# A change to a kernel

A Trainium2 kernel in raw Bass. Each change is traced through the code before it is run; then its result is given, and at the end why.

## The inputs

From the reference program:

~~~python
D_MODEL = 1024
BATCH = 1
SEQ = 512
DEPTH = 2
GRID_W = 64
CTX_LEN = 256
HEAD_DIM = 64
A_HEADS = 8
A_KV_HEADS = 2
B_HEADS = 8
WIN_R = 8
WIN_C = 16
C_HEADS = 4
C_DK = 128
C_DV = 128
CONV_K = 5
CHUNK = 64
Q_BLOCK = 128
D_FF = 4 * D_MODEL
N_BRANCH = 3
ROPE_BASE = 10000.0
EPS = 1e-6
A_Q = A_HEADS * HEAD_DIM
A_KV = A_KV_HEADS * HEAD_DIM
B_W = B_HEADS * HEAD_DIM
C_K = C_HEADS * C_DK
C_V = C_HEADS * C_DV
BRANCH_W = A_Q
IN_SPLITS = (A_Q, A_KV, A_KV, B_W, B_W, B_W, 2 * C_K + C_V, C_V, 2 * C_HEADS, 2 * C_HEADS, N_BRANCH * D_MODEL)
IN_OFFSETS = [int(o) for o in np.cumsum(IN_SPLITS)[:-1]]
N_IN = sum(IN_SPLITS)
F32 = jnp.float32
kernel_name = 'hybrid_dit_gqa_natten_gdelta'
_drawn_inputs = setup_inputs
def setup_inputs(seed: int = 0) -> dict:
    key = jax.random.key(seed)
    ks = jax.random.split(key, 24)
    def nrm(k, shape, scale):
        return scale * jax.random.normal(k, shape, F32)
    def gain(k, shape):
        return 1.0 + 0.02 * jax.random.normal(k, shape, F32)
    dt = jnp.exp(jax.random.uniform(ks[10], (DEPTH, 2, C_HEADS), F32, math.log(1e-3), math.log(1e-1)))
    return {
        'x': nrm(ks[0], (BATCH, SEQ, D_MODEL), 1.0),
        'c': nrm(ks[1], (BATCH, D_MODEL), 1.0),
        'ctx': nrm(ks[2], (BATCH, CTX_LEN, D_MODEL), 1.0),
        'c_ctx': nrm(ks[3], (D_MODEL,), 1.0),
        'w_mod': nrm(ks[4], (DEPTH, D_MODEL, 6 * D_MODEL), 0.5 * D_MODEL ** -0.5),
        'b_mod': nrm(ks[5], (DEPTH, 6 * D_MODEL), 0.01),
        'norm_mix': gain(ks[6], (DEPTH, D_MODEL)),
        'w_in': nrm(ks[7], (DEPTH, D_MODEL, N_IN), D_MODEL ** -0.5),
        'q_norm_a': gain(ks[8], (DEPTH, HEAD_DIM)),
        'k_norm_a': gain(ks[9], (DEPTH, HEAD_DIM)),
        'rpb_b': nrm(ks[11], (DEPTH, B_HEADS, 2 * WIN_R - 1, 2 * WIN_C - 1), 0.1),
        'conv_c': nrm(ks[12], (DEPTH, CONV_K, 2 * C_K + C_V), CONV_K ** -0.5),
        'a_log_c': jnp.log(jax.random.uniform(ks[13], (DEPTH, 2, C_HEADS), F32, 1.0, 16.0)),
        'dt_bias_c': dt + jnp.log(-jnp.expm1(-dt)),
        'o_norm_c': gain(ks[14], (DEPTH, C_DV)),
        'w_branch': nrm(ks[15], (DEPTH, N_BRANCH, BRANCH_W, D_MODEL), BRANCH_W ** -0.5),
        'w_out': nrm(ks[16], (DEPTH, D_MODEL, D_MODEL), D_MODEL ** -0.5),
        'norm_ffn': gain(ks[17], (DEPTH, D_MODEL)),
        'w_ffn1': nrm(ks[18], (DEPTH, D_MODEL, D_FF), D_MODEL ** -0.5),
        'w_ffn2': nrm(ks[19], (DEPTH, D_FF, D_MODEL), D_FF ** -0.5),
        'norm_final': gain(ks[20], (D_MODEL,)),
    }
def setup_inputs(seed=0):
    import zlib
    import numpy as np
    out = dict(_drawn_inputs(seed))
    spreads = {}
    factors = {'b_mod': 2.698,
     'norm_mix': 8.0,
     'q_norm_a': 8.0,
     'k_norm_a': 8.0,
     'rpb_b': 23.861,
     'o_norm_c': 8.0,
     'norm_ffn': 4.414,
     'norm_final': 8.768}
    for name, (base, spread) in spreads.items():
        noise = np.random.default_rng([zlib.crc32(name.encode()), seed]).standard_normal(out[name].shape)
        drawn = base * np.exp(spread * noise) if base else spread * noise
        out[name] = jnp.asarray(drawn.astype(out[name].dtype))
    for name, factor in factors.items():
        out[name] = (out[name] * factor).astype(out[name].dtype)
    return out
~~~

## The kernel

This version passes the check below. Parts that the changes do not touch are left out, as marked.

~~~python
from contextlib import ExitStack
import numpy as np
import concourse.bass as bass
from concourse import mybir
F32 = mybir.dt.float32
F32R = mybir.dt.float32r
ALU = mybir.AluOpType
ACT = mybir.ActivationFunctionType
AX = mybir.AxisListType
P = 128
D = 1024
KC = D // P
LAT, CTX = 512, 256
TOK = LAT + CTX
TT, LT = TOK // P, LAT // P
DEPTH = 2
GRID_W, ROWS = 64, LAT // 64
HD = 64
A_H, A_KV, B_H, C_H = 8, 2, 8, 4
WIN_R, WIN_C = 8, 16
# ... lines 21 to 31 left out
HALF = P // 2
# ... lines 33 to 35 left out
C_ID, C_ONE, C_BLK, C_ROT, C_UI, C_LI, C_TRI, C_IDH, C_COS, C_SIN, C_MASK = (
# ... lines 37 to 39 left out
def constants():
    c = np.zeros((P, C_N), np.float32)
    i = np.arange(P)
    same = (i[:, None] // 64) == (i[None, :] // 64)
# ... lines 44 to 51 left out
    row, col = (i % HALF)[:, None], np.arange(HALF)[None, :]
# ... lines 53 to 57 left out
    pair = (i % HD) // 2
# ... lines 59 to 63 left out
    for pat, (q0, k0) in enumerate(((2, 1), (0, 0), (6, 4))):
        col = 8 * (q0 + half) + i % 8
        c0 = np.clip(col - WIN_C // 2, 0, GRID_W - WIN_C)
# ... lines 67 to 74 left out
    def mark(self, *key, by=1):
        self.n += by
        self.book[(self.name,) + key] = self.n
        return self.sem, by
    def at(self, *key):
        if self.book["final"]:
            return self.sem, self.book[(self.name,) + key]
        return self.sem, 1
def program(nc, a, out, x_store, skew, bias_rows, z_store, book):
    book["final"] = book.get("final", False)
    with ExitStack() as ctx:
# ... lines 86 to 93 left out
        gains = sb("gains", [P, 2, 2, KC, 2])
        small = sb("small", [P, 64])
        eps = sb("eps", [P, 2])
# ... lines 97 to 139 left out
        ident, ones, blk, rot = (cst[:, c:c + P] for c in (C_ID, C_ONE, C_BLK, C_ROT))
# ... lines 141 to 143 left out
        sq_n, rs_n, ht = r(N0, 2, TOK), r(N0 + 2 * TOK, TOK), r(N0 + 3 * TOK, 3, TOK)
        ftmp = r(N0, 2, TOK)
        xT = r(XT0, KC, TOK)
        fin_T = r(0, KC, TOK)
        qT, kT = r(0, 4, TOK), r(3072, 4, TOK)
        ktok, vtok, Otok = r(6144, TT, 512), r(9216, TT, 512), r(12288, TT, 512)
# ... lines 150 to 158 left out
        csq, crr = r(U0 + 4096, 2, TOK), r(U0 + 6144, 2, TOK)
# ... lines 160 to 181 left out
        tiles = ([4, 5, 0, 1, 2, 3], [5, 4, 3, 2, 1, 0])
# ... lines 183 to 190 left out
        def square_home(k):
            return sq_n[:, k // 6, :] if k in (0, 6) else ht[:, k % 3, :]
        def conv_cols(l, j):
            return TOK if l == 0 or j >= 4 else LAT
# ... lines 195 to 207 left out
        spilled, x_back = sig("spilled"), sig("x_back")
# ... lines 209 to 212 left out
        act_done, dve_done, pool_done, pe_done = sig("act_done"), sig("dve_done"), sig("pool_done"), sig("pe_done")
# ... lines 214 to 217 left out
        def take(pe, *key):
            n = turn["n"]
            turn["n"] += 1
            book[("ps",) + key] = n
            if n >= 4:
                pe.wait_ge(ps_free[n % 4], 2 * (n // 4))
            return PS[n % 4]
        def full(*key):
            n = book.get(("ps",) + key, 0) if book["final"] else 0
            return ps_full[n % 4], n // 4 + 1
        def filled(*key):
            return ps_full[book[("ps",) + key] % 4], 1
        def pair(*key):
            return PS[book.get(("ps",) + key, 0) % 4]
        def runs(n):
            return ((0, CUT), (CUT, TOK)) if n == TOK else ((0, n),)
        def landing(n):
# ... lines 235 to 240 stand in the diff
            n = book.get(("ps",) + key, 0) if book["final"] else 0
            return ps_free[n % 4], 2 * (n // 4 + 1)
        def read_first(*key):
            sem, n = read(*key)
# ... lines 245 to 256 left out
        def cols(w, l, c0, n=P, r0=0, rn=KC):
            return w[l, r0 * P:(r0 + rn) * P, c0:c0 + n].rearrange("(k p) n -> p k n", p=P)
        c_order = [4, 5, 6, 7, 8, 9, 10, 11, 0, 1, 2, 3]
# ... lines 260 to 330 left out
        def _(pe):
            turn["n"] = 0
            mm, tr = nc.tensor.matmul, nc.tensor.transpose
# ... lines 334 to 388 left out
            def turn_values(key, src, i, into):
                pe.wait_ge(*i)
                ps = take(pe, *key)
                for t in range(TT):
                    last = tr(ps[:, t * P:t * P + P], src[:, t * P:t * P + P], ident)
                last.then_inc(*filled(*key))
# ... lines 395 to 402 left out
            def attention(l):
# ... lines 404 to 406 left out
                for p in range(len(work) + 2):
                    if p < len(work):
# ... lines 409 to 428 left out
                        for c0, (n0, n1) in runs:
                            for u in range(2):
                                lo = HD * u
# ... lines 432 to 435 left out
                    if p >= 2:
# ... lines 437 to 449 left out
                        for b in range(nk):
                            for u in range(2):
                                c0 = HD * (hp // 2 if br == "A" else 2 * hp + u)
# ... lines 453 to 459 left out
                        last.then_inc(*pe_done.mark("O", l, p - 2))
                    if 1 <= p <= len(work):
                        br, hp, t = work[p - 1]
                        nk = key_tiles(br, t)
                        for u in range(2):
                            pe.wait_ge(*act_done.at("exp", l, p - 1, u))
                            for b in range(nk):
                                to = PS[2][:, 512 * u + P * b:512 * u + P * b + P] if b < 4 else \
                                    PS[3][:, 256 * u + P * (b - 4):256 * u + P * (b - 4) + P]
                                last = tr(to, prob[br][(p - 1) % 2][:, u, b * P:b * P + P], ident)
                            last.then_inc(*pe_done.mark("T", l, p - 1, u))
                pe.wait_ge(*dve_done.at("o", l, len(work) - 1))
            def halves(out, left, right):
                for h in range(C_H):
                    for lo in (0, HALF):
# ... lines 475 to 480 stand in the diff
                rows = [flat(rbuf[d])[lo:lo + HALF, :] for lo in (0, HALF)]
                for c, lo in enumerate((0, HALF)):
                    mm(ps[:, 512 * c:512 * c + 256], ones[lo:lo + HALF, :], rows[c], start=True, stop=True)
                for c, lo in enumerate((0, HALF)):
                    last = mm(ps[lo:lo + HALF, 256:512], ones[lo:lo + HALF, 0:HALF], rows[c], start=True, stop=True)
                last.then_inc(*filled("bc", l, s, d))
            def key_products(ps, right, l, s):
                for d in range(2):
                    for h in range(C_H):
                        for lo in (0, HALF):
                            c0, o = tiles[d][s] * P + lo, 512 * d + h * HALF
# ... lines 492 to 494 left out
            def delta_keys(l, s):
                key_products(take(pe, "G", l, s), kT, l, s).then_inc(*filled("G", l, s))
            def delta_queries(l, s):
                key_products(take(pe, "Q", l, s), qT, l, s).then_inc(*filled("Q", l, s))
            def delta_turned(l, s):
                ps = take(pe, "AT", l, s)
                for d in range(2):
# ... lines 502 to 515 stand in the diff
                    for t in range(TT):
                        pe.wait_ge(*x_in[t].at())
                        ps = take(pe, "x", t)
                        for k in range(KC):
                            last = tr(ps[:, k * P:k * P + P], r(S0 + 1024 * t, 1024)[:, k * P:k * P + P], ident)
                        last.then_inc(*filled("x", t))
                if l == 0:
                    def params(ll):
                        pe.wait_ge(*params_in.at(ll))
                        ps = take(pe, "params", ll)
                        tr(ps[:, 0:P], prow[:, :], ident).then_inc(*filled("params", ll))
# ... lines 527 to 532 left out
                    last.then_inc(*filled("ss", 0, "mix"))
# ... lines 534 to 536 left out
                        if cb < 3:
                            modulation(0, cb + 1)
                        modulation_columns(0, cb)
                else:
# ... lines 541 to 548 stand in the diff
                for p in range(2, 15):
                    if p < 12:
                        j = c_order[p]
                        project(("c", l, j), weights(pe, l, "c", j), conv_cols(l, j))
# ... lines 553 to 558 stand in the diff
                        for t in range(TT):
                            last = tr(ps[:, 16 * t:16 * t + 16], baT[0:16, t * P:t * P + P], ident[0:16, 0:16])
                        last.then_inc(*filled("ba", l))
                    if p == 6:
                        pe.wait_ge(*dve_done.at("g", l))
                        ps = take(pe, "gc", l)
                        sums = ps[:, 0:32 * TT].rearrange("p (t n) -> p t n", t=TT)
                        mm(sums[:, :, 0:4], cst[:, C_UI:C_UI + P], gt[:, :, 0:4], start=True, stop=True)
                        mm(sums[:, :, 4:8], cst[:, C_LI:C_LI + P], gt[:, :, 4:8], start=True, stop=True)
                        mm(sums[:, :, 8:16], blk, gt[:, :, :], start=True, stop=True)
                        for c in range(2):
# ... lines 570 to 587 stand in the diff
                delta_keys(l, 0)
                if want_out(l, tiles[0][0]):
                    delta_queries(l, 0)
                delta_turned(l, 0)
                for s in range(TT):
                    turned = None
                    for i in range(5):
                        for d in range(2):
# ... lines 596 to 601 left out
                            last.then_inc(*filled("pw", l, s, d, i))
                        for d in range(2):
# ... lines 604 to 606 left out
                            halves(take(pe, "X", l, s, d, i), dst, xbuf[d]).then_inc(*filled("X", l, s, d, i))
# ... lines 608 to 615 left out
                    for d in range(2):
# ... lines 617 to 619 left out
                        for h in range(C_H):
                            for c, lo in enumerate((0, HALF)):
                                c0 = 512 * c + h * HALF
# ... lines 623 to 628 left out
                    for c in range(2):
                        n = 2 * s + c
                        S = state[:, n % 2, :, :]
                        rows = [slice(HALF * cc, HALF * cc + HALF) for cc in (c, 1 - c)]
# ... lines 633 to 759 left out
        def attention_scalar(eng, l):
            work = att_pairs(l)
            def exps(p, u):
# ... lines 763 to 770 left out
                nc.scalar.activation(prob[br][p % 2][:, u, 0:n], score_ps(l, p)[u][:, 0:n], ACT.Exp,
                                     bias=stat[:, sl, 0:1], accum_out=stat[:, sl, 1:2])\
# ... lines 773 to 800 left out
        def _(sp):
# ... lines 802 to 807 left out
            for n, (l, name, i, kn, pieces, _) in enumerate(slots):
                if (l, name, i) == (0, "qa", 0):
                    sp.wait_ge(*full("z", 0, 3))
                    for m, (lm, im) in enumerate(late):
                        if m >= 2 * NSPL:
                            lb, ib = late[m - 2 * NSPL]
                            cb, kk = divmod(ib, 4)
                            sp.wait_ge(*(pe_done.at("mod", lb, cb, kk) if kk < 3 else full("mod", lb, cb)))
# ... lines 816 to 829 left out
            for t in range(LT):
                sp.wait_ge(*read("fin", t))
# ... lines 832 to 834 left out
        def _(act):
            A = nc.scalar.activation
            def square(l, which, ntok, k):
# ... lines 838 to 840 left out
                A(square_home(k)[:, 0:ntok], xT[:, k, 0:ntok], ACT.Square).then_inc(*act_done.mark("sq", l, which, k))
            def root_table():
                act.wait_ge(*dve_done.at("eps"))
                A(small[:, 62:63], eps[:, 0:1], ACT.Sqrt)
            def norm(l, which, ntok, first=0):
                if first == 0:
                    root_table()
                for k in range(first, KC):
                    square(l, which, ntok, k)
                if which == "ffn":
# ... lines 851 to 862 stand in the diff
                    act.wait_ge(*dve_done.at("gain", l, int(which == "ffn")))
                if which == "fin":
                    for k in FIN_POOL:
                        act.wait_ge(*pool_done.at("hx", l, which, k))
                        A(fin_T[:, k, 0:ntok], ht[:, k % 3, 0:ntok], ACT.Copy, scale=pcols[:, 0, k:k + 1])\
                            .then_inc(*act_done.mark("fin", k))
                    return
                w = int(which == "ffn")
                for k in range(KC):
                    if k % 2 == 0:
                        act.wait_ge(*dve_done.at("scaled", l, which, k))
# ... lines 874 to 876 left out
                    else:
                        act.wait_ge(*dve_done.at("scaled", l, which, k))
                        for t0, t1, c in spans(ntok):
                            A(ht[:, k % 3, t0:t1], ht[:, k % 3, t0:t1], ACT.Identity, scale=gains[:, l, w, k, c:c + 1],
                              bias=modcs[:, l, 24 * w + k, c:c + 1]).then_inc(*act_done.mark("aff", l, which, k))
                        act.wait_ge(*act_done.at("aff", l, which, k))
                        A(hh[:, k, 0:ntok], ht[:, k % 3, 0:ntok], ACT.Copy).then_inc(*act_done.mark("hhi", l, which, k))
            sent = [0]
            def high(l, name, i=0, ahead=2, cap=None):
                last = where[l, name, i][2] + ahead
                last = min(last, len(order) - 1 if cap is None else where[cap][2])
                while sent[0] <= last:
# ... lines 889 to 894 left out
                    A(slot_view(wh, n % NSPL, *slot), w, ACT.Copy).then_inc(*act_done.mark("whi", *slot))
# ... lines 896 to 911 left out
            for l in range(DEPTH):
# ... lines 913 to 931 left out
                for p in range(15):
                    if p < 12:
# ... lines 934 to 936 left out
                        if p >= 2:
                            act.wait_ge(*dve_done.at("conv", l, c_order[p - 2]))
                        ps = landed(conv_cols(l, j), "c", l, j)
                        if conv_cols(l, j) == LAT:
                            A(craw[:, j % 2, 2:2 + LAT], ps[:, 0:LAT], ACT.Copy).then_inc(*free("c", l, j))
                        else:
                            A(craw[:, j % 2, 2:2 + LAT], ps[:, 0:LAT], ACT.Copy).then_inc(*free("c", l, j, by=1))
                            A(craw[:, j % 2, LAT + 6:TOK + 6], ps[:, LAT:TOK], ACT.Copy).then_inc(*free("c", l, j, by=1))
# ... lines 945 to 954 left out
                    if p == 1:
                        act.wait_ge(*full("baT", l))
                        A(baT[0:16, :], landed(TOK, "baT", l)[0:16, :], ACT.Copy).then_inc(*free("baT", l))
                    if p == 2:
                        decays(l)
                    if 2 <= p < 14 and c_order[p - 2] < 8:
                        j = c_order[p - 2]
                        act.wait_ge(*act_done.at("silu", l, j))
                        if j not in (0, 1, 4, 5):
                            act.wait_ge(*full("css", l, j - 2))
# ... lines 965 to 976 stand in the diff
                        silu_gate(l, p - 12)
                silu_gate(l, 3)
                for m in range(4):
# ... lines 980 to 987 left out
                def delta_decays(l, s, d):
# ... lines 989 to 991 left out
                    A(flat(wbuf[d]), flat(wbuf[d]), ACT.Exp, scale=-1.0).then_inc(*act_done.mark("W", l, s, d))
# ... lines 993 to 1014 left out
                for s in range(TT):
# ... lines 1016 to 1030 left out
                    for c in range(2):
                        for d in range(2):
                            n, lo = 2 * s + c, 64 * (c if d == 0 else 1 - c)
# ... lines 1034 to 1063 left out
                for j in range(6):
                    n = TOK if j >= 4 else nt
                    act.wait_ge(*full("ass", l, j))
                    A(arr[:, 0:n], pair("ass", l, j)[:, 0:n], ACT.Sqrt, scale=1.0 if j < 4 else 1.0 / HD,
                      bias=eps[:, 1:2] if j < 4 else eps[:, 0:1])\
# ... lines 1069 to 1118 left out
                for j in range(FF // P):
# ... lines 1120 to 1128 left out
                    A(fh[:, j // GF % 2, j % GF, 0:nt], f, ACT.Copy).then_inc(*act_done.mark("fhi", l, j))
# ... lines 1130 to 1141 left out
            for t in range(LT):
                act.wait_ge(*full("fin", t))
                A(r(16384 + 1024 * t, 1024), pair("fin", t)[:, :], ACT.Copy).then_inc(*free("fin", t))
        @block.vector
        def _(dve):
            V = nc.vector
            def square_sum(l, which, ntok, k):
                dve.wait_ge(*act_done.at("sq", l, which, k))
                dve.wait_ge(*(dve_done.at("sum", l, which, k - 1) if k > 1 else act_done.at("sq", l, which, 0)))
# ... lines 1151 to 1166 stand in the diff
                            V.scalar_tensor_tensor(out=fin_T[:, k, 0:ntok], in0=xT[:, k, 0:ntok], scalar=pcols[:, 0, k:k + 1],
# ... lines 1168 to 1185 stand in the diff
                        dve.wait_ge(*act_done.at("hhi", l, which, m))
                        if m % 2 == 0:
                            for t0, t1, c in spans(ntok):
                                V.scalar_tensor_tensor(out=hl[:, m, t0:t1], in0=ht[:, m % 3, t0:t1],
                                                       scalar=modcs[:, l, 24 * w + m, c:c + 1],
                                                       in1=hh[:, m, t0:t1].bitcast(F32), op0=ALU.add, op1=ALU.subtract)\
# ... lines 1192 to 1195 left out
            def attention(l):
                work = att_pairs(l)
                for p in range(len(work) + 2):
                    if p < len(work):
                        br, hp, t = work[p]
                        n = key_tiles(br, t) * P
                        dve.wait_ge(*pe_done.at("S", l, p))
                        for u in range(2):
                            ps, sl = score_ps(l, p)[u], 2 * (p % 4) + u
                            if br == "B" and t < LT:
                                h = 2 * hp + u
                                dve.wait_ge(*pool_done.at("E", l, h))
                                V.tensor_tensor(ps[:, 0:256], ps[:, 0:256], ebias[:, h % 4, (1, 0, 0, 2)[t], :], ALU.add)\
                                    .then_inc(*dve_done.mark("bias", l, p, u))
                                dve.wait_ge(*dve_done.at("bias", l, p, u))
                            V.tensor_reduce(stat[:, sl, 0:1], ps[:, 0:n], AX.X, ALU.max, negate=True)\
                                .then_inc(*dve_done.mark("max", l, p, u))
                    if 1 <= p <= len(work):
                        sums = stat[:, 2 * ((p - 1) % 4):2 * ((p - 1) % 4) + 2, 1:2]
                        dve.wait_ge(*act_done.at("exp", l, p - 1, 1))
                        V.reciprocal(sums, sums).then_inc(*dve_done.mark("rsum", l, p - 1))
# ... lines 1217 to 1250 left out
            def norm_gain(l, w):
                dve.wait_ge(*read("modT", l, 6 * w + 3))
                V.scalar_tensor_tensor(out=gains[:, l, w, :, :], in0=modcs[:, l, 24 * w + 8:24 * w + 16, :], scalar=1.0,
                                       in1=along(pcols[:, l, R_MIX + 8 * w:R_MIX + 8 * w + 8], 2),
                                       op0=ALU.add, op1=ALU.mult).then_inc(*dve_done.mark("gain", l, w))
            V.memset(eps[:, 0:1], EPS)
            V.memset(eps[:, 1:2], HD * EPS).then_inc(*dve_done.mark("eps"))
            V.memset(ccol[:, :, :], 0.0).then_inc(*dve_done.mark("ccol0"))
            for l in range(DEPTH):
                nt = TOK if l == 0 else LAT
                pcol, modc = pcols[:, l, :], modcs[:, l, :, :]
                if l == 0:
                    def params(ll):
                        dve.wait_ge(*full("params", ll))
                        V.tensor_copy(pcols[:, ll, :], pair("params", ll)[:, 0:P]).then_inc(*free("params", ll))
                        dve.wait_ge(*read("params", ll))
                    for t in range(TT):
                        dve.wait_ge(*full("x", t))
                        V.tensor_copy(xT[:, :, t * P:t * P + P], pair("x", t)[:, :].rearrange("p (k n) -> p k n", k=KC))\
                            .then_inc(*free("x", t))
                    dve.wait_ge(*act_done.at("root0"))
                    V.reciprocal(small[:, 16:16 + TT], small[:, 8:8 + TT]).then_inc(*dve_done.mark("rs0"))
                    params(0)
                    for cb in range(4):
                        modulation(0, cb)
# ... lines 1276 to 1283 stand in the diff
                    V.tensor_tensor(gt[:, :, :], pair("ba", l)[:, 0:96].rearrange("p (t n) -> p t n", t=TT)[:, :, 8:16],
                                    abc[:, 1, :].unsqueeze(1).to_broadcast([P, TT, 8]), ALU.add)\
                        .then_inc(*free("ba", l, by=1))
                    dve.wait_ge(*read("ba", l))
                    V.scalar_tensor_tensor(out=gtmp[:, :, :], in0=gt[:, :, :], scalar=-1.0, in1=gt[:, :, :],
                                           op0=ALU.mult, op1=ALU.max).then_inc(*dve_done.mark("absa", l))
# ... lines 1290 to 1294 left out
                    dve.wait_ge(*act_done.at("expA", l))
                    dve.wait_ge(*dve_done.at("sp", l))
                    V.scalar_tensor_tensor(out=gt[:, :, :], in0=gt[:, :, :], scalar=-1.0,
                                           in1=abc[:, 0, :].unsqueeze(1).to_broadcast([P, TT, 8]),
# ... lines 1299 to 1308 stand in the diff
                        if p >= 2:
                            dve.wait_ge(*act_done.at("silu", l, c_order[p - 2]))
                        W = conv_cols(l, j) if conv_cols(l, j) == LAT else TOK + 4
                        for q in range(CONV):
                            tap = pcol[:, R_CONV + 12 * q + j:R_CONV + 12 * q + j + 1]
                            if q == 0:
                                ins = V.tensor_scalar(cacc[:, j % 2, 0:W], craw[:, j % 2, 0:W], tap, None, ALU.mult)
                            else:
                                dve.wait_ge(*dve_done.at("tap", l, j, q - 1))
                                ins = V.scalar_tensor_tensor(out=cacc[:, j % 2, 0:W], in0=craw[:, j % 2, q:q + W],
                                                             scalar=tap, in1=cacc[:, j % 2, 0:W], op0=ALU.mult, op1=ALU.add)
# ... lines 1320 to 1345 stand in the diff
                dve.wait_ge(*act_done.at("gex0", l))
                V.tensor_tensor(gex[:, :, 0, :], gex[:, :, 0, :], bg[:, :, 0:8], ALU.mult)\
                    .then_inc(*dve_done.mark("gb", l))
                seen = set()
# ... lines 1350 to 1356 left out
                def delta_keys(l, s, d):
# ... lines 1358 to 1363 left out
                    V.tensor_tensor(pbuf[d], pbuf[d], p2buf[d], ALU.mult).then_inc(*dve_done.mark("A", l, s, d))
# ... lines 1365 to 1376 left out
                for s in range(TT):
# ... lines 1378 to 1398 left out
                    for c in range(2):
# ... lines 1400 to 1410 left out
                        for d in range(2):
                            t, cc = tiles[d][s], (c if d == 0 else 1 - c)
                            if out_wanted:
                                lo = 64 * cc
# ... lines 1415 to 1528 left out
            V.tensor_copy(pcols[:, 0, 0:KC], pair("params", DEPTH)[:, 0:KC]).then_inc(*free("params", DEPTH))
            norm(DEPTH, "fin", LAT)
        @block.gpsimd
        def _(pool):
# ... lines 1533 to 1537 left out
            def params(l):
                if l:
                    pool.wait_ge(*full("params", l - 1))
                rows = lambda v: v.rearrange("(k p) -> k p", p=P)
                one = lambda v: v.rearrange("(a n) -> a n", a=1)
                if l == DEPTH:
                    return [(prow[0:KC, :], rows(a["norm_final"]))]
                out_ = [(prow[R_BMOD:R_BMOD + 48, :], rows(a["b_mod"][l])),
                        (prow[R_MIX:R_MIX + KC, :], rows(a["norm_mix"][l])),
                        (prow[R_FFN:R_FFN + KC, :], rows(a["norm_ffn"][l]))]
                for q in range(CONV):
                    out_.append((prow[R_CONV + 12 * q:R_CONV + 12 * q + 12, :], rows(crow[l, q])))
                out_.append((prow[R_ONORM:R_ONORM + 1, :], one(a["o_norm_c"][l])))
                for row, name in ((R_QN, "q_norm_a"), (R_KN, "k_norm_a")):
                    for u in range(2):
                        out_.append((prow[row:row + 1, u * HD:u * HD + HD], one(a[name][l])))
                out_.append((prow[R_FIN:R_FIN + 1, :], rows(a["norm_final"])[0:1, :]))
                return out_
            def load_params(l):
                for dst, src in params(l):
                    pool.dma_start(dst, src).then_inc(*params_in.mark(l, by=16))
            def split(l, name, i=0):
                w = raw_weights(pool, l, name, i)
                n = where[l, name, i][2]
                pool.wait_ge(*act_done.at("whi", l, name, i))
                G.tensor_tensor(slot_view(wl, n % NSPL, l, name, i), w,
# ... lines 1564 to 1570 stand in the diff
            load_params(0)
            for l in range(DEPTH):
                nt = TOK if l == 0 else LAT
                if l:
                    pool.wait_ge(*dve_done.at("g", l - 1))
                for u, name in enumerate(("a_log_c", "dt_bias_c")):
                    pool.dma_start(abc[:, u, :], a[name][l].rearrange("(a d) h -> a (d h)", a=1).to_broadcast([P, 8]))\
# ... lines 1578 to 1583 left out
                pool.wait_ge(*dve_done.at("scaled", l, "mix", KC - 1))
                pool.dma_start(x_store, R[:, XT0:RN]).then_inc(*spilled.mark(l, by=16))
# ... lines 1586 to 1589 left out
                pool.wait_ge(*spilled.at(l))
                if l == 0:
# ... lines 1592 to 1597 left out
                    for rr in range(8):
                        pool.dma_start(bias_rows[:, :, 8 * rr:8 * rr + 8, :, :].rearrange("l h c k e -> (l h) c (k e)"),
                                       skew[:, :, :, 7 - rr:15 - rr, :].rearrange("l h c k e -> (l h) c (k e)"))\
                            .then_inc(*skewed.mark("rows", by=16))
                def delta_masks(l, s, d):
                    t = tiles[d][s]
# ... lines 1604 to 1610 stand in the diff
                        .then_inc(*pool_done.mark("R", l, s, d))
                def delta_betas(l, s, d):
                    t = tiles[d][s]
                    if s:
                        pool.wait_ge(*full("X", l, s - 1, d, 4))
                    G.tensor_tensor(p2buf[d], over_heads(masks[m_strict[d]]), along(nbeta[:, t, 4 * d:4 * d + 4], HALF),
                                    ALU.mult).then_inc(*pool_done.mark("MB", l, s, d))
                def delta_queries(l, s, d):
                    t = tiles[d][s]
                    pool.wait_ge(*read("bc", l, s, d))
                    G.tensor_tensor(qdbuf[s % 2][d], qT[:, :, t * P:t * P + P].rearrange("p h (c n) -> p c h n", c=2),
                                    qdbuf[s % 2][d], ALU.mult).then_inc(*pool_done.mark("qd", l, s, d))
                    pool.wait_ge(*read("Q", l, s))
                    pool.wait_ge(*act_done.at("W", l, s, d))
                    G.tensor_tensor(aqbuf[d], aqbuf[d], wbuf[d], ALU.mult).then_inc(*pool_done.mark("QW", l, s, d))
# ... lines 1626 to 1628 left out
                def delta_keys(l, s, d):
                    t = tiles[d][s]
                    if s == 0:
                        pool.wait_ge(*read("vtok", l, 3))
                        pool.wait_ge(*read("ktok", l, 3))
# ... lines 1634 to 1640 left out
                    G.tensor_tensor(vbbuf[d], vtok[:, t, :].rearrange("p (h n) -> p h n", h=C_H),
                                    along(bg[:, t, 4 * d:4 * d + 4]), ALU.mult).then_inc(*pool_done.mark("vb", l, s, d))
# ... lines 1643 to 1716 left out
                def bias(h):
# ... lines 1718 to 1784 left out
~~~

## The check

Each version is built for the chip and then run in the instruction-level simulator with its race detector on. The run must end, and the outputs must be finite and agree with the reference within bounds. A version can fail by a data race, a semaphore race, a deadlock, NaN or inf, wrong values, a read of memory that it has not written, or a refusal by the build. The simulator fills memory that was never written with NaN and refuses most reads of bytes that still belong to an earlier tile.

## Change 1, to the kernel above

~~~diff
--- before.py
+++ after.py
@@ -235,6 +235,8 @@
             return LAT - CUT if n == TOK else 0
         def landed(n, *key):
             return pair(*key)[:, landing(n):landing(n) + n]
+        def spread_at(n):
+            return 128 if n == TOK else 0
         def free(*key, by=2):
             return ps_free[book.get(("ps",) + key, 0) % 4], by
         def read(*key):
@@ -475,6 +477,9 @@
                         last = mm(out[lo:lo + HALF, h * HALF:h * HALF + HALF], left[lo:lo + HALF, h, :],
                                   right[lo:lo + HALF, h, :], start=True, stop=True)
                 return last
+            def head_spread(l, j):
+                pe.wait_ge(*dve_done.at("crr", l, j))
+                spread(take(pe, "csp", l, j), crr[:, j % 2, :], conv_cols(l, j)).then_inc(*filled("csp", l, j))
             def delta_decays(l, s, d):
                 pe.wait_ge(*pool_done.at("R", l, s, d))
                 ps = take(pe, "bc", l, s, d)
@@ -502,14 +507,26 @@
                     pe.wait_ge(*dve_done.at("A", l, s, d))
                     last = halves(ps[:, 512 * d:512 * d + 256], pbuf[d], over_heads(ident_half))
                 last.then_inc(*filled("AT", l, s))
+            def quarter_sums(ps, sq, n, start=True, stop=True):
+                w = n // 4
+                for g in range(4):
+                    last = mm(ps[32 * g:32 * g + 32, 0:w], ones[:, 0:32], sq[:, g * w:g * w + w], start=start, stop=stop)
+                return last
+            def spread(ps, rows, n):
+                w, c0 = n // 4, spread_at(n)
+                for g in range(4):
+                    last = mm(ps[:, c0 + g * w:c0 + g * w + w], ones[32 * g:32 * g + 1, :], rows[32 * g:32 * g + 1, 0:w],
+                              start=True, stop=True)
+                return last
             def norm(l, which, ntok):
                 ps = take(pe, "ss", l, which)
                 for k in (KC - 3, KC - 2, KC - 1):
                     pe.wait_ge(*(dve_done.at("sum", l, which, k) if k == KC - 3 else act_done.at("sq", l, which, k)))
-                    sq = sq_n[:, 0, :] if k == KC - 3 else square_home(k)
-                    for t0, t1 in ((0, LAT), (LAT, TOK))[:1 if ntok == LAT else 2]:
-                        last = mm(ps[:, t0:t1], ones, sq[:, t0:t1], start=(k == KC - 3), stop=(k == KC - 1))
-                last.then_inc(*filled("ss", l, which))
+                    last = quarter_sums(ps, sq_n[:, 0, :] if k == KC - 3 else square_home(k), ntok,
+                                        start=(k == KC - 3), stop=(k == KC - 1))
+                last.then_inc(*pe_done.mark("ss", l, which))
+                pe.wait_ge(*dve_done.at("rs", l, which))
+                spread(ps, rs_n, ntok).then_inc(*filled("ss", l, which))
             pe.wait_ge(*consts_in.at())
             for l in range(DEPTH):
                 if l == 0:
@@ -541,8 +558,6 @@
                     norm(l, "mix", TOK)
                 first = [(("c", l, c_order[p]), weights(pe, l, "c", c_order[p])) for p in range(2)]
                 project_three(first + [(("baT", l), weights(pe, l, "ba"))], TOK, lambda k: dve_done.at("h", l, "mix", k))
-                if l == 0:
-                    params(1)
                 for p in range(2):
                     slot_read(l, "c", c_order[p], "c", l, c_order[p])
                 slot_read(l, "ba", 0, "baT", l)
@@ -553,6 +568,8 @@
                         slot_read(l, "c", j, "c", l, j)
                     else:
                         gate_project(l, p - 12)
+                    if p == 4 and l == 0:
+                        params(1)
                     if p == 2:
                         pe.wait_ge(*read("baT", l))
                         ps = take(pe, "ba", l)
@@ -570,18 +587,18 @@
                             last = mm(sums[:, :, 16 + 8 * c:24 + 8 * c], blk[:, 64 * c:64 * c + 1].to_broadcast([P, P]),
                                       gt[:, :, :], start=True, stop=True)
                         last.then_inc(*filled("gc", l))
+                    if p >= 4 and c_order[p - 4] < 8:
+                        head_spread(l, c_order[p - 4])
                     if p >= 3 and c_order[p - 3] < 8:
                         j = c_order[p - 3]
                         pe.wait_ge(*act_done.at("csq", l, j))
-                        ps = take(pe, "css", l, j)
-                        for t0, t1 in ((0, LAT), (LAT, TOK))[:1 if conv_cols(l, j) == LAT else 2]:
-                            last = mm(ps[:, t0:t1], ones, csq[:, j % 2, t0:t1], start=True, stop=True)
-                        last.then_inc(*filled("css", l, j))
+                        quarter_sums(take(pe, "css", l, j), csq[:, j % 2, :], conv_cols(l, j)).then_inc(*filled("css", l, j))
                     if 5 <= p < 9:
-                        turn_values(("ktok", l, p - 5), kT[:, p - 5, :], dve_done.at("l2", l, p - 1), ktok)
+                        turn_values(("ktok", l, p - 5), kT[:, p - 5, :], read("csp", l, p - 1), ktok)
                     if 6 <= p < 10:
                         turn_values(("vtok", l, p - 6), vT4[:, p - 6, :], act_done.at("silu", l, p + 2), vtok)
                 gate_project(l, 3)
+                head_spread(l, c_order[11])
                 pe.wait_ge(*read("ktok", l, 3))
                 for d in range(2):
                     delta_decays(l, 0, d)
@@ -851,12 +868,16 @@
                     high(l, "ff1", 2, ahead=0)
                 if l and which == "mix":
                     high(l, "ba", ahead=0)
-                act.wait_ge(*full("ss", l, which))
                 if l == 0 and which == "mix":
+                    act.wait_ge(*full("ss", l, which))
                     A(rs_n[:, 0:ntok], pair("ss", l, which)[:, 0:ntok], ACT.Copy).then_inc(*free("ss", l, which))
                 else:
-                    A(rs_n[:, 0:ntok], pair("ss", l, which)[:, 0:ntok], ACT.Sqrt, scale=1.0 / D, bias=eps[:, 0:1])\
-                        .then_inc(*free("ss", l, which))
+                    act.wait_ge(*pe_done.at("ss", l, which))
+                    A(rs_n[:, 0:ntok // 4], pair("ss", l, which)[:, 0:ntok // 4], ACT.Sqrt, scale=1.0 / D, bias=eps[:, 0:1])\
+                        .then_inc(*act_done.mark("root", l, which))
+                if which == "fin":
+                    act.wait_ge(*full("ss", l, which))
+                    A(rs_n[:, 0:ntok], pair("ss", l, which)[:, 0:ntok], ACT.Copy).then_inc(*free("ss", l, which))
                 if l == 0 and which == "mix":
                     high(l, "ba", ahead=0)
                 if which == "ffn" or l == 0:
@@ -965,12 +986,14 @@
                         n = conv_cols(l, j)
                         A(csq[:, j % 2, 0:n], (qT, kT)[j // 4][:, j % 4, 0:n], ACT.Square)\
                             .then_inc(*act_done.mark("csq", l, j))
+                    if p == 3:
+                        act.wait_ge(*spilled.at(l))
                     if p >= 3 and c_order[p - 3] < 8:
                         j = c_order[p - 3]
                         act.wait_ge(*full("css", l, j))
                         if j not in (4, 5):
-                            act.wait_ge(*dve_done.at("l2", l, c_order[c_order.index(j) - 2] if j > 5 or j in (2, 3) else 6 + j))
-                        n = conv_cols(l, j)
+                            act.wait_ge(*full("csp", l, c_order[c_order.index(j) - 2] if j > 5 or j in (2, 3) else 6 + j))
+                        n = conv_cols(l, j) // 4
                         A(crr[:, j % 2, 0:n], pair("css", l, j)[:, 0:n], ACT.Sqrt, bias=eps[:, 0:1])\
                             .then_inc(*free("css", l, j))
                     if p >= 12:
@@ -1151,16 +1174,18 @@
                 V.tensor_tensor(sq_n[:, 0, 0:ntok], sq_n[:, 0, 0:ntok], square_home(k)[:, 0:ntok], ALU.add)\
                     .then_inc(*dve_done.mark("sum", l, which, k))
             def inverse_root(l, which, ntok):
-                dve.wait_ge(*read("ss", l, which))
-                V.reciprocal(rs_n[:, 0:ntok], rs_n[:, 0:ntok]).then_inc(*dve_done.mark("rs", l, which))
+                dve.wait_ge(*act_done.at("root", l, which))
+                V.reciprocal(rs_n[:, 0:ntok // 4], rs_n[:, 0:ntok // 4]).then_inc(*dve_done.mark("rs", l, which))
             def norm(l, which, ntok):
                 if (l, which) == (0, "mix"):
                     dve.wait_ge(*read("x", TT - 1))
                     dve.wait_ge(*read("ss", l, which))
                 else:
                     inverse_root(l, which, ntok)
-                    dve.wait_ge(*dve_done.at("rs", l, which))
+                    dve.wait_ge(*full("ss", l, which))
+                rs = rs_n
                 if which == "fin":
+                    dve.wait_ge(*read("ss", l, which))
                     dve.wait_ge(*read("params", DEPTH))
                     for k in range(KC):
                         if k not in FIN_POOL:
@@ -1168,18 +1193,23 @@
                                                    in1=rs_n[:, 0:ntok], op0=ALU.mult, op1=ALU.mult)\
                                 .then_inc(*dve_done.mark("fin", k))
                     return
+                if (l, which) != (0, "mix"):
+                    rs = pair("ss", l, which)[:, spread_at(ntok):spread_at(ntok) + ntok]
                 w = int(which == "ffn")
                 dve.wait_ge(*dve_done.at("gain", l, w))
                 for k in range(KC + 1):
+                    if k == KC and (l, which) != (0, "mix"):
+                        dve.wait_ge(*dve_done.at("scaled", l, which, KC - 1))
+                        V.memset(small[:, 61:62], 0.0).then_inc(*free("ss", l, which))
                     if k < KC and k >= 3:
                         dve.wait_ge(*dve_done.at("h", l, which, k - 3))
                     if k < KC and k % 2:
-                        V.tensor_tensor(ht[:, k % 3, 0:ntok], xT[:, k, 0:ntok], rs_n[:, 0:ntok], ALU.mult)\
+                        V.tensor_tensor(ht[:, k % 3, 0:ntok], xT[:, k, 0:ntok], rs[:, 0:ntok], ALU.mult)\
                             .then_inc(*dve_done.mark("scaled", l, which, k))
                     elif k < KC:
                         for t0, t1, c in spans(ntok):
                             V.scalar_tensor_tensor(out=ht[:, k % 3, t0:t1], in0=xT[:, k, t0:t1],
-                                                   scalar=gains[:, l, w, k, c:c + 1], in1=rs_n[:, t0:t1],
+                                                   scalar=gains[:, l, w, k, c:c + 1], in1=rs[:, t0:t1],
                                                    op0=ALU.mult, op1=ALU.mult).then_inc(*dve_done.mark("scaled", l, which, k))
                     if k:
                         m = k - 1
@@ -1276,8 +1306,6 @@
                         modulation_columns(0, cb)
                     norm_gain(0, 0)
                 norm(l, "mix", TOK)
-                if l == 0:
-                    params(1)
                 def decays(l):
                     dve.wait_ge(*read_first("ba", l))
                     dve.wait_ge(*abc_in.at(l))
@@ -1299,10 +1327,18 @@
                                            op0=ALU.mult, op1=ALU.mult).then_inc(*dve_done.mark("g", l))
                     V.tensor_scalar(nbeta[:, :, :], bg[:, :, 0:8], -1.0, None, ALU.mult)\
                         .then_inc(*dve_done.mark("nbeta", l))
-                dve.wait_ge(*spilled.at(l))
                 dve.wait_ge(*dve_done.at("h", l, "mix", KC - 1))
                 V.memset(craw[:, :, :], 0.0).then_inc(*dve_done.mark("craw0", l))
+                def head_scaled(j):
+                    n = conv_cols(l, j)
+                    x = (qT, kT)[j // 4][:, j % 4, 0:n]
+                    dve.wait_ge(*full("csp", l, j))
+                    V.scalar_tensor_tensor(out=x, in0=x, scalar=float(P) ** -0.5 if j < 4 else 1.0,
+                                           in1=pair("csp", l, j)[:, spread_at(n):spread_at(n) + n], op0=ALU.mult, op1=ALU.mult)\
+                        .then_inc(*free("csp", l, j))
                 for p in range(15):
+                    if p >= 4 and c_order[p - 4] < 8:
+                        head_scaled(c_order[p - 4])
                     if p < 12:
                         j = c_order[p]
                         dve.wait_ge(*read("c", l, j))
@@ -1320,26 +1356,24 @@
                             ins.then_inc(*dve_done.mark(*(("tap", l, j, q) if q < CONV - 1 else ("conv", l, j))))
                     if p == 2:
                         decays(l)
+                    if p == 4 and l == 0:
+                        params(1)
                     if p == 6:
                         dve.wait_ge(*full("gc", l))
                         V.tensor_copy(gcs[:, :, :], pair("gc", l)[:, 0:32 * TT].rearrange("p (t n) -> p t n", t=TT))\
                             .then_inc(*free("gc", l))
                     if p >= 3 and c_order[p - 3] < 8:
                         j = c_order[p - 3]
-                        n = conv_cols(l, j)
-                        x = (qT, kT)[j // 4][:, j % 4, 0:n]
+                        n = conv_cols(l, j) // 4
                         dve.wait_ge(*read("css", l, j))
                         V.reciprocal(crr[:, j % 2, 0:n], crr[:, j % 2, 0:n]).then_inc(*dve_done.mark("crr", l, j))
-                        dve.wait_ge(*dve_done.at("crr", l, j))
-                        V.scalar_tensor_tensor(out=x, in0=x, scalar=float(P) ** -0.5 if j < 4 else 1.0,
-                                               in1=crr[:, j % 2, 0:n], op0=ALU.mult, op1=ALU.mult)\
-                            .then_inc(*dve_done.mark("l2", l, j))
                     for name, dst, m in (("ktok", ktok, p - 5), ("vtok", vtok, p - 6)):
                         if 0 <= m < 4:
                             dve.wait_ge(*full(name, l, m))
                             V.tensor_copy(dst[:, :, m * P:m * P + P],
                                           pair(name, l, m)[:, 0:TOK].rearrange("p (t n) -> p t n", t=TT))\
                                 .then_inc(*free(name, l, m))
+                head_scaled(c_order[11])
                 dve.wait_ge(*read("gc", l))
                 V.tensor_tensor(gtmp[:, :, :], gcs[:, :, 8:16], gcs[:, :, 0:8], ALU.subtract)\
                     .then_inc(*dve_done.mark("gdiff", l))
@@ -1564,7 +1598,7 @@
                                 slot_view(wh, n % NSPL, l, name, i).bitcast(F32), ALU.subtract)\
                     .then_inc(*pool_done.mark("wlo", l, name, i))
             def normed(l, which, ntok, ks):
-                pool.wait_ge(*dve_done.at("rs", l, which))
+                pool.wait_ge(*read("ss", l, which))
                 for k in ks:
                     G.tensor_tensor(ht[:, k % 3, 0:ntok], xT[:, k, 0:ntok], rs_n[:, 0:ntok], ALU.mult)\
                         .then_inc(*pool_done.mark("hx", l, which, k))
@@ -1604,7 +1638,7 @@
                     if s == 0:
                         pool.wait_ge(*read("gc", l))
                         pool.wait_ge(*dve_done.at("nbeta", l))
-                        pool.wait_ge(*dve_done.at("l2", l, 3))
+                        pool.wait_ge(*read("csp", l, 3))
                     if s:
                         pool.wait_ge(*full("bc", l, s - 1, d))
                     G.tensor_tensor(rbuf[d], over_heads(masks[m_cum[d]]), along(gt[:, t, 4 * d:4 * d + 4], HALF), ALU.mult)\
~~~

### Trace

1. The hunks in order.
- `spread_at(n)`: column offset 128 for n = 768, otherwise 0.
- PE `head_spread`: waits for "crr", takes a new PSUM pair "csp".
- PE `quarter_sums`: four matmuls into partitions 32g..32g+32, columns 0:n/4. `spread`: four one-row matmuls with operands at partition 32g. `norm` marks `pe_done` "ss", waits for "rs", and spreads into the same pair.
- PE and DVE `params(1)` move to p = 4.
- PE: "css" uses `quarter_sums`; "ktok" waits for `read("csp")`; a last `head_spread(l, 3)` follows the loop.
- ACT `norm`: Sqrt on n/4 columns, marks "root"; "fin" copies the spread pair into `rs_n`.
- ACT C loop: `spilled` wait at p = 3; Sqrt into `crr` waits for `full("csp")`.
- DVE: `inverse_root` waits for "root"; `rs` is read from PSUM; a memset frees "ss"; the `spilled` wait is removed; `head_scaled` is new.
- Pool: waits change to `read("ss")` and `read("csp", l, 3)`.

2. Which `spread` executes first? Layer 0 "mix" takes the `if l == 0` branch; `norm(l, "mix", TOK)` is in the `else`. The first is therefore `head_spread(0, c_order[0])` at p = 4, with j = 4. `conv_cols(0, 4)` = 768, so w = 192 and c0 = 128.

3. Do its outputs stay inside a bank? `pair("fin", t)[:, :]` is copied to 1024 columns, so a pair is two banks of 512 fp32 values. The columns are g=0: 128:320, g=1: 320:512, g=2: 512:704, g=3: 704:896. No matmul crosses column 512. Two matmuls write each bank, on all 128 partitions, because the stationary operand `ones[32g:32g+1, :]` has 128 columns.

4. Are the two writers of one bank ordered? Both operands of matmul g start at partition 32g with K = 1. The Trainium skill, "TensorE: Matmul & The Clock Gate", states that the row tile is the start partition of `lhsT` and `rhs`, and that matmuls in distinct row groups run concurrently, starting about 4 ns apart. So g=0 (row 0) and g=1 (row 32) both write bank 0, quadrants 0 to 3. g=2 (row 64) and g=3 (row 96) both write bank 1. The loop in `spread` holds no wait between them, and the only semaphore is `then_inc` on `last`. The Trainium skill, "PSUM — Partial Sum Buffer", states that different row tiles may not access one bank at the same time, that software must synchronise them, and that such writes to one bank × quadrant raise the collision error even at four columns. These are 192 columns wide. In-order start and end do not stop the writes from overlapping.

5. Does the unchanged code contradict this? In `delta_decays`, full-width products from rows 0 and 64 go to `ps[:, 512 * c:512 * c + 256]`, a separate bank per row tile. The second pair and `halves` write `lo:lo + HALF`, different quadrants per row tile. The unchanged code keeps row tiles apart by bank or by quadrant, and `spread` does neither. For n = 512 (w = 128, c0 = 0) all four row tiles write bank 0. The conflict stands at p = 4 of layer 0.

6. Is anything met earlier? `quarter_sums` first runs at p = 3 for j = 4. All four matmuls use rows 0 to 127 and write quadrants 0, 1, 2, 3 of bank 0, columns 0:192. These are column tiles on disjoint partitions, which the same PSUM page allows. In `norm`, `start=True` at k = 5 clears bits only on the quadrant written, so the four groups accumulate independently through k = 6, 7. Output starts 0, 32, 64, 96 are valid tile positions. This closes.

7. Values. Quadrant g, column i of "css" holds the sum for token 192g + i. ACT writes `crr[:, j % 2, 0:192]` on 128 partitions and DVE inverts it. `spread` reads row 32g, columns 0:192, all written, and places token 192g + i at column 128 + 192g + i. `head_scaled` reads 128:896, which matches. It has one PSUM tensor input, which is legal.

8. Reuse of `crr` slots. j = 6 (p = 5) shares slot 0 with j = 4 and waits for `full("csp", l, 4)`, after PE's read. j = 7 waits for 5; j = 0 for 6; j = 1 for 7; j = 2 gives `c_order[8]` = 0; j = 3 gives 1. Every overwrite follows the spread of the previous holder.

9. The removed `spilled` wait. The spill reads `R[:, XT0:RN]`. ACT waits for it at p = 3, before the first write of `crr`, but `csq` for j = 4 is written at p = 2 and DVE's `craw` memset now has no such wait. Whether `csq` or `craw` lie inside XT0:RN depends on U0 and lines 150 to 158, which are left out, as are ACT's waits in lines 945 to 954.

10. Deadlock in the rotation, layer 0. With n0 the index of ("c", 6), PE takes at p=2 c6, ba; p=3 c7, css4; p=4 c8, params1, csp4, css5; p=5 c9, csp5, css6, ktok0. Each take waits for the pair four places back.
- c8 needs c6 freed (ACT p=2); params1 needs ba (DVE p=2); csp4 needs c7 (ACT p=3) and "crr" 4 (DVE p=3).
- css5 needs css4 (ACT p=3). c9 needs c8 (ACT p=4).
- csp5 needs params1, freed by DVE at p=4 after `head_scaled(4)` and conv 8, and "crr" 5 from the same trip.
- css6 needs csp4, freed at the head of DVE p=4. ktok0 needs `read("csp", 0, 4)`.
- At p=7, css0 is not yet due; `c_order[4]` = 8 skips, so the rotation thins.
- After the loop, `head_spread(l, 3)` needs "crr" 3 from DVE p=14, then `head_scaled(3)` frees it.
No cycle appears on the printed lines.

11. `norm` counts. "ss" gets one `filled` and one `free` of 2: from the memset for mix and ffn, from ACT's Copy for "fin". The memset waits for "scaled" at k = 7, which follows the earlier DVE reads of the pair. `spread` overwrites the sums only after "rs", which follows "root", so ACT's read of the pair is complete. In "fin", the Copy into `rs_n` waits for `full("ss")`, after PE's read of `rs_n`. `small[:, 61:62]` differs from column 62 used by `root_table`. The same row-tile conflict as step 4 recurs here, later.

12. Weighing. The conflict in `spread` has no closing line and arises on every schedule, first at `head_spread(0, 4)`, from row tiles 0 and 32 in bank 0. A possible race with the spill rests on unseen addresses and would be of the same kind. Values and semaphore counts come out consistent. The forecast is a PSUM bank conflict, reported as a race; a pass follows only if the check leaves concurrent row tiles unmodelled.

Verdict before the run: it fails with a data race (chance of passing: 22 in 100).

### Result

The version failed with a data race.

~~~text
PsumBankConflict: PSUM bank conflict (core 0): PE WRITE(ps1) and the earlier PE WRITE(ps1) both use PSUM bank 2, partitions 0-31, and nothing orders them: the earlier instruction is PE instruction #487 and engine PE is only synchronized with PE instructions through #437. PSUM collision: two Tensor Engine matmuls from different row tiles (stationary operands at SBUF partitions 0 and 32, tiling mode 32x128) write the same PSUM bank quadrant (partitions 0-127 and 0-127) without ordering. The PE array runs different row tiles of one tiling mode concurrently; on trn2 this is NRT error 1004 (PSUM_COLLISION) at 4 or more fp32 columns per matmul and silently wrong sums at 1-2 columns.
Prior Instruction I-620 :  PE Matmult wait:S[ps_free1]>=12 out=[dt.float32@ps1_set+128:[[1024, 128], [1, 192]]] in=[dt.float32@R_set+21504:[[27648, 1], [1, 192]], dt.float32@cst_set+128:[[2208, 1], [1, 128]]] start_tensor_calc=True stop_tensor_calc=True tile_size=(32, 128) tile_position=(0, 0) 
Current Instruction I-621 :  PE Matmult out=[dt.float32@ps1_set+320:[[1024, 128], [1, 192]]] in=[dt.float32@R_set+906240:[[27648, 1], [1, 192]], dt.float32@cst_set+70784:[[2208, 1], [1, 128]]] start_tensor_calc=True stop_tensor_calc=True tile_size=(32, 128) tile_position=(32, 0) 
~~~

## Trying a fix

Step 4 of the trace found this fault. I-620 and I-621 are g = 0 and g = 1 of `spread`: operands at partitions 0 and 32, outputs `ps1` columns 128:320 and 320:512, both in bank 2. A repair must put all four matmuls on one row tile.

~~~diff
--- before.py
+++ after.py
@@ -516,5 +516,5 @@
                 w, c0 = n // 4, spread_at(n)
                 for g in range(4):
-                    last = mm(ps[:, c0 + g * w:c0 + g * w + w], ones[32 * g:32 * g + 1, :], rows[32 * g:32 * g + 1, 0:w],
+                    last = mm(ps[:, c0 + g * w:c0 + g * w + w], ident[:, 32 * g:32 * g + 1].to_broadcast([P, P]), rows[:, 0:w],
                               start=True, stop=True)
                 return last
~~~

Column 32g of `ident`, broadcast to 128 columns, selects row 32g with K = 128, so every product uses the same full-height row tile. The kernel already broadcasts a `blk` column this way. The zero weights meet only written, finite rows, since Sqrt and reciprocal cover all 128 partitions; counts and waits stay unchanged. What remains is a fault hidden behind the first, most likely the removed `spilled` wait or the rotation of pairs; neither shows on the printed lines. Chance of passing: 85 in 100.

The patched version passed the check.

The patched version passed, so `spread` on one full-height row tile clears the conflict and no second fault shows in the simulator; it was not run on a chip. This cures the fault and gives up only the overlap between row tiles. "A repair must put all four matmuls on one row tile" is too strong: a bank per row tile, or a wait between them, would also do. `norm` calls the same `spread`, so it is mended too.

## Why change 1 failed

The rule comes from the message and from the Trainium skill, "PSUM — Partial Sum Buffer", which agree: two row tiles of one tiling mode may not write one bank × quadrant unsynchronised. By that page a chip would raise `PSUM_COLLISION` at this width (not run).

Before the change the "css" and "ss" sums used the whole of `ones` with full-height operands. All their matmuls shared one row tile, so the order of the queue was enough.

The trace in hindsight. The trace's forecast was right. Step 4 decided it, with the columns of step 3.

Step 5 is false at "keeps row tiles apart by bank or by quadrant": in `delta_decays`, row 0 writes partitions 0-127 of `ps[:, 0:256]` and row 64 writes `ps[64:128, 256:512]`, the same bank and two shared quadrants. Their stationary shapes differ (64×128, 64×64), so different tiling modes likely protect them.

Step 9 rested on left-out addresses; the patched version also lacks DVE's `spilled` wait and the simulator reported no race. Step 10 credits the freeing of "ba" to DVE, whose `by=1` gives one of two increments; the other is left out. The patched version keeps that rotation and ended. Step 11 is too broad where it gives "ss" its free "from the memset for mix and ffn": the memset is guarded by `(l, which) != (0, "mix")`, and for layer 0 "mix" ACT's Copy into `rs_n` frees the pair.

To carry over. When a change issues matmuls whose operands start at different SBUF partitions, list each one's row tile, tile size, PSUM bank and output quadrants for every width used. Two row tiles of one tiling mode need separate banks or quadrants, or a wait or an explicit drain between them.
